# A change to a kernel

A Trainium2 kernel in raw Bass. Each change is traced through the code before it is run; then its result is given, and at the end why.

## The inputs

From the reference program:

~~~python
D_MODEL = 1024
BATCH = 1
SEQ = 1024
DEPTH = 1
DEC_BATCH = 8
DEC_SEQ = 4
PAST_LEN = 8192
PAGE_SIZE = 128
D_A = D_MODEL // 2
H_A = 4
DK = D_A // H_A
DV = D_A // H_A
D_B = D_MODEL - D_A
POOL_WINDOWS = (2, 4, 8, 16)
POOL_GROUP = D_B // len(POOL_WINDOWS)
POOL_HIST = max(POOL_WINDOWS) - 1
D_MIX = D_A + D_B
D_IN = 4 * D_A + D_B
CHUNK = 64
N_EXPERTS = 32
TOP_K = 4
D_FF = 1024
SWIGLU_LIMIT = 7.0
SWIGLU_ALPHA = 1.702
EPS = 1e-6
kernel_name = "hymba_hgrn2_pool_moe_adaln_step"
_drawn_inputs = setup_inputs
def setup_inputs(seed: int = 0) -> dict:
    key = jax.random.key(seed)
    ks = jax.random.split(key, 24)
    f32 = jnp.float32
    nrm = lambda k, shp, s: jax.random.normal(k, shp, f32) * s
    return {
        "x_prompt": nrm(ks[0], (BATCH, SEQ, D_MODEL), 1.0),
        "x_sample": nrm(ks[1], (DEC_BATCH, DEC_SEQ, D_MODEL), 1.0),
        "state_hgrn": nrm(ks[2], (DEPTH, DEC_BATCH, H_A, DK, DV), 0.5),
        "state_pool": nrm(ks[3], (DEPTH, DEC_BATCH, POOL_HIST, D_B), 1.0),
        "c_prompt": nrm(ks[4], (BATCH, D_MODEL), 1.0),
        "c_sample": nrm(ks[5], (DEC_BATCH, D_MODEL), 1.0),
        "w_ada": nrm(ks[6], (DEPTH, D_MODEL, 6 * D_MODEL), 0.5 * D_MODEL ** -0.5),
        "b_ada": nrm(ks[7], (DEPTH, 6 * D_MODEL), 0.02),
        "norm1": 1.0 + nrm(ks[8], (DEPTH, D_MODEL), 0.02),
        "norm2": 1.0 + nrm(ks[9], (DEPTH, D_MODEL), 0.02),
        "w_in": nrm(ks[10], (DEPTH, D_MODEL, D_IN), D_MODEL ** -0.5),
        "lower_bounds": nrm(ks[11], (DEPTH + 1, D_A), 0.5),
        "hgrn_norm": 1.0 + nrm(ks[12], (DEPTH, H_A, DV), 0.02),
        "w_pool": nrm(ks[13], (DEPTH, len(POOL_WINDOWS), POOL_GROUP, POOL_GROUP), POOL_GROUP ** -0.5),
        "pool_scale": 1.0 + nrm(ks[14], (DEPTH, D_B), 0.1),
        "w_out": nrm(ks[15], (DEPTH, D_MIX, D_MODEL), D_MIX ** -0.5),
        "w_router": nrm(ks[16], (DEPTH, D_MODEL, N_EXPERTS), D_MODEL ** -0.5),
        "b_router": nrm(ks[17], (DEPTH, N_EXPERTS), 0.01),
        "w_gu": nrm(ks[18], (DEPTH, N_EXPERTS, D_MODEL, 2 * D_FF), D_MODEL ** -0.5),
        "b_gu": nrm(ks[19], (DEPTH, N_EXPERTS, 2 * D_FF), 0.02),
        "w_down": nrm(ks[20], (DEPTH, N_EXPERTS, D_FF, D_MODEL), D_FF ** -0.5),
        "b_down": nrm(ks[21], (DEPTH, N_EXPERTS, D_MODEL), 0.02),
        "final_norm": 1.0 + nrm(ks[22], (D_MODEL,), 0.02),
    }
def setup_inputs(seed=0):
    import zlib
    import numpy as np
    out = dict(_drawn_inputs(seed))
    spreads = {}
    factors = {'norm1': 3.156,
     'norm2': 3.0,
     'hgrn_norm': 5.531,
     'b_router': 20.056,
     'b_gu': 8.0,
     'b_down': 42.403,
     'final_norm': 7.897}
    for name, (base, spread) in spreads.items():
        noise = np.random.default_rng([zlib.crc32(name.encode()), seed]).standard_normal(out[name].shape)
        drawn = base * np.exp(spread * noise) if base else spread * noise
        out[name] = __import__('jax').numpy.asarray(drawn.astype(out[name].dtype))
    for name, factor in factors.items():
        out[name] = (out[name] * factor).astype(out[name].dtype)
    return out
~~~

## The kernel

This version passes the check below. Parts that the changes do not touch are left out, as marked.

~~~python
from contextlib import ExitStack
import concourse.bass as bass
from concourse import mybir
F32 = mybir.dt.float32
F32R = mybir.dt.float32r
BF16 = mybir.dt.bfloat16
I32 = mybir.dt.int32
U32 = mybir.dt.uint32
ALU = mybir.AluOpType
ACT = mybir.ActivationFunctionType
AX = mybir.AxisListType.X
P = 128
# ... lines 13 to 29 left out
FF = 1024
FT = FF // P
# ... lines 32 to 65 left out
def mixing(nc, a, scratch, out, keep):
    s = Signals(nc, "mix")
    with ExitStack() as ctx:
# ... lines 69 to 143 left out
        S = sb("S", [P, HW])
# ... lines 145 to 398 left out
        def _(pe):
# ... lines 400 to 542 left out
            def project_out_sample(t):
                pe.wait_ge(s["oT"], t + 1)
                pe.wait_ge(s["pool_y"], t + 1)
                W = D // H
# ... lines 547 to 736 left out
        def _(act):
# ... lines 738 to 750 left out
            def norm_in_sample():
                act.wait_ge(s["rows_n"], 16 * (2 + NB))
                quarter = slice(NS, 2 * NS)
# ... lines 754 to 756 left out
            def split_weights(panel, units=range(KT // 2)):
# ... lines 758 to 760 left out
                for u in units:
                    act.activation(fq[:, panel, 0, 2 * u:2 * u + 2, :], raw[:, 2 * u:2 * u + 2, :], ACT.Copy).then_inc(s["fq_hi"], 1)
# ... lines 763 to 765 left out
            def high_part(n, T):
# ... lines 767 to 772 left out
                for half, bank in enumerate(turn_ps(n)):
                    act.wait_ge(s["hT_ps"], 2 * n + half + 1)
                    act.activation(dst[:, half * 4:half * 4 + 4, 0, at:at + T], bank[:, 0:4 * T].rearrange("p (k t) -> p k t", k=4), ACT.Copy).then_inc(s["h_hi"], 1)
            def high_raw(n, T):
                if n:
                    act.wait_ge(s["hT_out"], 16 * n)
                for half, bank in enumerate(turn_ps(n)):
                    act.wait_ge(s["h_lo"], 2 * n + half + 1)
                    act.activation(hTf[:, half * 4 * T:(half + 1) * 4 * T], bank[:, 0:4 * T], ACT.Copy).then_inc(s["h_raw"], 1)
# ... lines 782 to 806 left out
            def keep_v(t):
                act.wait_ge(s["v_mm"], t + 1)
                act.wait_ge(s["carried"], t + 1)
                act.activation(vx[:, :, HIST:HIST + P], X3[:, :].rearrange("p (h t) -> p h t", h=H), ACT.Copy).then_inc(s["vx"], 1)
            def keep_row():
                act.wait_ge(s["sam_mm"], 1)
                act.activation(sample["row0"], X2[:, 0:P], ACT.Copy).then_inc(s["row_s"], 1)
            def keep_v_sample(t):
                act.wait_ge(s["v_mm"], t + 1)
                act.activation(vxs[:, :, :, HIST:HIST + TS], X2[:, 0:H * NS].rearrange("p (h b t) -> p h b t", h=H, b=NB), ACT.Copy)
                act.activation(vtc, X2[:, 0:H * NS], ACT.Copy).then_inc(s["vtc"], 1)
            def keep_hist():
                act.wait_ge(s["hist_ps"], 1)
                act.activation(vxs[:, :, :, 0:HIST], X3[:, 0:H * NB * HIST].rearrange("p (h b t) -> p h b t", h=H, b=NB), ACT.Copy).then_inc(s["vx"], 1)
            def keep_i_sample():
                act.wait_ge(s["sam_mm"], 2)
                for m in range(H):
                    last = act.activation(sample["v"][0:NS, m * P:(m + 1) * P], X3[m * NS:(m + 1) * NS, 0:P], ACT.Copy)
# ... lines 825 to 830 left out
            def keep_i(t):
                act.wait_ge(s["i_mm"], t + 1)
                act.activation(v[:, :], X2[:, :], ACT.Copy).then_inc(s["v"], 1)
# ... lines 834 to 836 left out
            def k_rows(t, T, bank):
                act.wait_ge(s["kT_ps"], t + 1)
                act.activation(of(T)["kT"][0:T, :], bank[0:T, :], ACT.Copy).then_inc(s["kT"], 1)
# ... lines 840 to 847 left out
            def o_cols(t, T):
                act.wait_ge(s["oT_ps"], t + 1)
                act.activation(of(T)["mixT"][:, 0:H * T], T0[:, 0:H * T], ACT.Copy).then_inc(s["oT"], 1)
# ... lines 851 to 859 left out
            def h2_low(t, T):
                act.wait_ge(s["h2T_ps"], 2 * t + 1)
                act.activation(h2T[:, 0:4 * T], T0[:, 0:4 * T], ACT.Copy).then_inc(s["h2T_lo"], 1)
# ... lines 863 to 903 left out
            for p in range(2, EARLY):
                store_mod(p)
                act.wait_ge(s["spread"], p + 1)
                act.activation(add1[:, (p - 2) * 512:(p - 1) * 512], ada_ps[p][:, :], ACT.Copy).then_inc(s["add1"], 1)
# ... lines 908 to 968 left out
            act.activation(row_p[:, :], X2[:, :], ACT.Copy).then_inc(s["vrow"], 1)
            act.wait_ge(s["vrow_ps"], 2)
            act.activation(row_s, X0[0:NS, :], ACT.Copy).then_inc(s["vrow"], 1)
# ... lines 972 to 983 left out
        def _(dve):
# ... lines 985 to 999 left out
            def norm_in(n, T):
                col = 6 + n % 2
                invert(rs, T, col, 1, "1", n + 1)
                for half in range(2):
                    cut = slice(half * 512, (half + 1) * 512)
                    row = xs[n % 2][:, cut]
                    dve.scalar_tensor_tensor(out=row, in0=row, scalar=rs[:, col:col + 1], in1=mul1[:, cut], op0=ALU.mult, op1=ALU.mult).then_inc(s["h0"], 1)
                    dve.wait_ge(s["h0"], 2 * n + half + 1)
                    dve.tensor_tensor(row, row, add1[:, cut], ALU.add).then_inc(s["h1"], 1)
# ... lines 1009 to 1011 left out
            def norm_in_sample():
# ... lines 1013 to 1018 left out
                for half in range(2):
                    cut = slice(half * 512, (half + 1) * 512)
                    dve.scalar_tensor_tensor(out=xs_in[:, cut], in0=xs_in[:, cut], scalar=r, in1=mul_in[:, cut], op0=ALU.mult, op1=ALU.mult).then_inc(s["h0"], 1)
                    dve.wait_ge(s["h0"], 2 * TILES + half + 1)
                    dve.tensor_tensor(xs_in[:, cut], xs_in[:, cut], add_in[:, cut], ALU.add).then_inc(s["h1"], 1)
            def split_weights(panel, units=range(KT // 2)):
                raw = (w_v, w_i)[panel]
                for u in units:
                    dve.wait_ge(s["fq_hi"], panel * 4 + u + 1)
                    cut = slice(2 * u, 2 * u + 2)
                    dve.tensor_tensor(fq[:, panel, 1, cut, :], raw[:, cut, :], fq[:, panel, 0, cut, :].bitcast(F32), ALU.subtract).then_inc(s["fq_lo"], 1)
            def low(n, T):
                dst, at = part_of(n, T)
                for half, bank in enumerate(turn_ps(n)):
                    dve.wait_ge(s["h_hi"], 2 * n + half + 1)
                    cut = slice(half * 4, half * 4 + 4)
                    dve.tensor_tensor(dst[:, cut, 1, at:at + T], bank[:, 0:4 * T].rearrange("p (k t) -> p k t", k=4),
                                      dst[:, cut, 0, at:at + T].bitcast(F32), ALU.subtract).then_inc(s["h_lo"], 1)
# ... lines 1037 to 1109 left out
            def residual(t, j):
# ... lines 1111 to 1114 left out
                cut = slice(j * 512, (j + 1) * 512)
                dve.tensor_tensor(h2[:, cut], (X0, X1)[j][:, :], gate1[:, cut], ALU.mult).then_inc(s["half"], 1)
                dve.wait_ge(s["half"], 4 * t + j + 1)
                last = dve.tensor_tensor(xr[:, cut], xr[:, cut], h2[:, cut], ALU.add)
# ... lines 1119 to 1125 left out
            def residual_sample():
                W = D // H
                dve.wait_ge(s["out_mm"], 2 * TILES + 2)
                for g in range(H):
                    cut = slice(g % 2 * W, g % 2 * W + W)
                    dve.tensor_tensor(h2_s[:, g // 2, cut], L0[g * NS:(g + 1) * NS, 0:W], gate1_s[:, g // 2, cut], ALU.mult).then_inc(s["half"], 1)
# ... lines 1132 to 1149 left out
            def norm_out(t, T):
                invert(rs, T, 1, 1, "2", t + 1)
                for half in range(2):
                    cut = slice(half * 512, (half + 1) * 512)
                    dve.scalar_tensor_tensor(out=h2[0:T, cut], in0=xr[0:T, cut], scalar=rs[0:T, 1:2], in1=mul2[0:T, cut], op0=ALU.mult, op1=ALU.mult).then_inc(s["half"], 1)
                    dve.wait_ge(s["half"], 4 * t + half + 3)
                    dve.tensor_tensor(h2[0:T, cut], h2[0:T, cut], add2[0:T, cut], ALU.add).then_inc(s["h2"], 1)
# ... lines 1157 to 1263 left out
            for half in range(2):
                cut = slice(half * 512, (half + 1) * 512)
                dve.wait_ge(s["spread"], half + 1)
                dve.scalar_tensor_tensor(out=mul1[:, cut], in0=ada_ps[half][:, :], scalar=1.0, in1=n1[:, cut], op0=ALU.add, op1=ALU.mult).then_inc(s["mul1"], 1)
# ... lines 1268 to 1643 left out
def experts(nc, a, scratch, out, keep):
# ... lines 1645 to 1650 left out
    with ExitStack() as ctx:
# ... lines 1652 to 1677 left out
        gate, up = pair[:, 0:512], pair[:, 512:1024]
        act1 = sb("actm", [P, FF])
        aT = sb("aT", [P, FT, 2, P], F32R)
        y = act1
        act_t = act1[:, 512:1024]
        pg = [[ps(f"pg{u}{b}") for b in range(2)] for u in range(2)]
        py = [ps("py0"), ps("py1")]
        pt = [ps("pt0"), ps("pt1")]
# ... lines 1686 to 1704 left out
        z = [py, pg[0], pg[1], pt]
# ... lines 1706 to 1738 left out
        def part(T, u):
            return slice(None) if T == TAILS[0] else u
# ... lines 1741 to 1816 left out
                sp.wait_ge(s[f"out{j}"], 16 * (ALL // 3))
        @block.gpsimd
        def _(pool):
            def load_slots(item):
                first = field(pool, item, 2, SLOTS - ITEM - TAIL)
                pool.dma_start(idx[:, :], scratch["slots"][bass.ds(first, P), :]).then_inc(s["idx"], 16)
                for T, rows in zip(TAILS, (idx_t, idx_u)):
                    for g in range(P // T):
                        pool.dma_start(rows[g * T:(g + 1) * T, :], scratch["slots"][bass.ds(first + P, T), :]).then_inc(s["idx"], 16)
            def gather(item):
                pool.wait_ge(s["idx"], item * 112)
                pool.sem_inc(s["met"], 1)
                pool.indirect_dma_start(xg[:, :], None, scratch["h2"][:, :],
                                        bass.IndirectOffsetOnAxis(ap=idx[:, 0:1], axis=0)).then_inc(s["xg"], 16)
            def gather_tail():
                pool.indirect_dma_start(xg_t[:, :], None, scratch["h2"][:, :],
                                        bass.IndirectOffsetOnAxis(ap=idx_u[0:TAIL, 0:1], axis=0)).then_inc(s["xg_t"], 16)
            def rotate(item):
                pool.wait_ge(s["xg"], item * 16 + 16)
                pool.wait_ge(s["xg_t"], item * 16 + 16)
                pool.sem_inc(s["met"], 1)
                pool.tensor_copy(nxt[:, :], idx[:, :])
                pool.tensor_copy(nxt_t[:, :], idx_t[:, :])
                pool.tensor_copy(nxt_u[:, :], idx_u[:, :]).then_inc(s["nxt"], 1)
                pool.wait_ge(s["nxt"], item + 1)
                load_slots(item + 1)
            pool.indirect_dma_start(xg[:, :], None, scratch["h2"][:, :],
                                    bass.IndirectOffsetOnAxis(ap=idx[:, 0:1], axis=0)).then_inc(s["xg"], 16)
            gather_tail()
            for g in range(P // TAILS[0]):
                pool.dma_start(idx_t[g * TAILS[0]:(g + 1) * TAILS[0], :], scratch["slots"][P:P + TAILS[0], :]).then_inc(s["first_idx_t"], 16)
            pool.dma_start(now[:, :], scratch["slots"][0:P, :]).then_inc(s["y_out"], 32)
            pool.wait_ge(s["table"], 16)
            pool.wait_ge(s["first_idx_t"], 16 * (P // TAILS[0]))
            rotate(0)
            def head(i):
                pool.wait_ge(s["x_ps"], i * 2 + 2)
                gather(i + 1)
                pool.wait_ge(s["y_out"], i * 32 + 32)
                pool.sem_inc(s["met"], 1)
                pool.tensor_copy(now[:, :], nxt[:, :])
                pool.tensor_copy(now_t[:, :], nxt_t[:, :])
                pool.tensor_copy(now_u[:, :], nxt_u[:, :]).then_inc(s["now"], 1)
                pool.wait_ge(s["now"], i + 1)
                pool.wait_ge(s["xt_ps"], i + 1)
                pool.sem_inc(s["met"], 1)
                gather_tail()
                rotate(i + 1)
            def scatter(i, tail, done, ends):
                if tail:
                    pool.wait_ge(s["y_t"], i + 2)
                    pool.sem_inc(s["met"], 1)
                    pool.indirect_dma_start(scratch["acc"][:, :], bass.IndirectOffsetOnAxis(ap=now_u[0:tail, 1:2], axis=0),
                                            pair[0:tail, :], None, compute_op=ALU.add).then_inc(s[done], 16)
                pool.wait_ge(s["y0"], i + 2)
                pool.wait_ge(s["y1"], i + 2)
                pool.sem_inc(s["met"], 1)
                pool.indirect_dma_start(scratch["acc"][:, :], bass.IndirectOffsetOnAxis(ap=now[:, 1:2], axis=0),
                                        y[:, :], None, compute_op=ALU.add).then_inc(s[done], 16 if tail else 32)
                if ends:
                    pool.wait_ge(s["idx"], i * 112 + 224)
                    pool.sem_inc(s["met"], 1)
            def item(i, tail):
                with pool.If(field(pool, i + 1, 0, IDLE) < IDLE):
                    scatter(i, tail, "y_out", False)
                with pool.Else():
                    scatter(i, tail, "last", True)
            per_class(pool, item, head)
            pool.wait_ge(s["rows"], 32)
            for t, T in tiles[:TILES]:
                pool.wait_ge(s[f"acc{t}"], 16)
                pool.tensor_tensor(acc[t][0:T, :], acc[t][0:T, :], gate2[0:T, :], ALU.mult).then_inc(s["gated"], 1)
        @block.tensor
        def _(pe):
            def transpose_rows(item, half, bank=pt[1]):
                if half == 0:
                    pe.wait_ge(s["xg"], item * 16 + 16)
                elif bank is pt[1]:
                    pe.wait_ge(s["xlo"], item * 2 + 1)
                for c in range(4):
# ... lines 1897 to 1906 stand in the diff
                pe.matmul(py[n][:, :], aT[:, kt, 0, :], lo[q % RING][:, n, :], start=False, stop=False)
            def down_lo(kt, n):
                return pe.matmul(py[n][:, :], aT[:, kt, 1, :], hi[(GU + kt) % RING][:, n, :], start=False, stop=(kt == KT - 1))
            def tail_rows(i, T):
                pe.wait_ge(s["xg_t"], i * 16 + 16)
                pe.sem_inc(s["met"], 1)
                for kt in range(KT):
                    last = pe.transpose(pt[0][:, kt * T:(kt + 1) * T], xg_t[0:T, kt * P:(kt + 1) * P], identm[0:T, 0:T])
                last.then_inc(s["xt_ps"], 1)
            def tail_bias(T):
                W = per_group(T)
                for u in range(W // 256):
                    for g in range(P // T):
                        pe.matmul(py[u][g * T:(g + 1) * T, :], sel[:, 0:T],
                                  bgu[:, :].rearrange("e (u n) -> e u n", u=2)[:, part(T, u), g * W:(g + 1) * W], start=True, stop=False)
            def tail_up(kt, T):
                W = per_group(T)
                for u in range(W // 256):
                    for g in range(P // T):
                        last = pe.matmul(py[u][g * T:(g + 1) * T, :], xs_t[:, kt * T:(kt + 1) * T], raw[kt][:, part(T, u), g * W:(g + 1) * W],
                                         start=False, stop=(kt == KT - 1))
                return last
            def tail_act(i, T):
                pe.wait_ge(s["act_t"], i + 1)
                for c in range(per_group(T) // P):
                    last = pe.transpose(pg[0][0][:, c * P:(c + 1) * P], act_t[:, c * P:(c + 1) * P], identm[:, :])
                last.then_inc(s["aTt_ps"], 1)
            def tail_down(kt, T):
                W = per_group(T)
                g, c = kt // (W // P), kt % (W // P)
                for n in range(P // T):
                    last = pe.matmul(pg[1][0][n * T:(n + 1) * T, 0:W], aT_t(T)[:, c, g * T:(g + 1) * T],
                                     raw[KT + kt // 2][:, kt % 2, n * W:(n + 1) * W], start=(kt == 0), stop=(kt == KT - 1))
                return last
            def down_tail(i, first, T):
                for c in range(2):
                    pe.wait_ge(s[f"raw{KT + first // 2 + c}"], i * 16 + 16)
                for k in range(4):
                    last = tail_down(first + k, T)
                return last
            HEAD, FOOT = 4, 4
            def bias(i, b):
                if b == 0:
                    pe.wait_ge(s["sel"], i + 1)
                    pe.wait_ge(s["xlo"], i * 2 + 2)
                    pe.wait_ge(s["y_t"], i + 1)
                pe.wait_ge(s["up"], i * 2 + 1 + b)
                for u in range(2):
                    pe.matmul(pg[u][b][:, :], sel[:, :], bgu[:, u * FF + b * 512:u * FF + (b + 1) * 512], start=True, stop=False)
            def up_grain(i, q):
                kt, b = ORDER[q]
                pe.wait_ge(s["lo"], i * GRAINS + q + 1)
                wh, wl = hi[q % RING], lo[q % RING]
                for u in range(2):
                    pe.matmul(pg[u][b][:, :], xs[:, kt, 0, :], wh[:, u, :], start=False, stop=False)
                    pe.matmul(pg[u][b][:, :], xs[:, kt, 0, :], wl[:, u, :], start=False, stop=False)
                for u in range(2):
                    last = pe.matmul(pg[u][b][:, :], xs[:, kt, 1, :], wh[:, u, :], start=False, stop=(kt == KT - 1))
                last.then_inc(s["used"], 1)
            def down_grain(i, kt):
                pe.wait_ge(s["lo"], i * GRAINS + GU + kt + 1)
                for n in range(2):
                    down_hi(kt, n)
                if kt % 4 == 0:
                    pe.wait_ge(s["alo"], i * 2 + kt // 4 + 1)
                for n in range(2):
                    last = down_lo(kt, n)
                last.then_inc(s["used"], 1)
            def head(i):
                for q in range(HEAD):
                    if q < 2:
                        bias(i, q)
                    up_grain(i, q)
            def item(i, tail):
                if tail:
                    tail_rows(i, tail)
                else:
                    for name in ("xt_ps", "gt_mm", "aTt_ps", "yt_mm"):
                        pe.sem_inc(s[name], 1)
                for q in range(HEAD, GU):
                    if tail and q in TAILED:
                        pe.wait_ge(s["lo"], i * GRAINS + q + 1)
                    if tail and q == min(TAILED):
                        pe.wait_ge(s["xt"], i + 1)
                        pe.wait_ge(s["y0"], i + 1)
                        pe.wait_ge(s["y1"], i + 1)
                        pe.sem_inc(s["met"], 1)
                        tail_bias(tail)
                    if tail:
                        for k in TAILED.get(q, ()):
                            last = tail_up(k, tail)
                        if q == GU - 5:
                            last.then_inc(s["gt_mm"], 1)
                    up_grain(i, q)
                transpose_act(i, 0)
# ... lines 2002 to 2012 stand in the diff
                    if tail and kt == 0:
# ... lines 2014 to 2020 stand in the diff
                for kt in range(FOOT, KT - 2):
                    down_grain(i, kt)
                pe.wait_ge(s["lo"], i * GRAINS + GRAINS)
                for n in range(2):
                    for kt in (KT - 2, KT - 1):
                        down_hi(kt, n)
                        last = down_lo(kt, n)
                        if n and kt == KT - 2:
                            last.then_inc(s["used"], 1)
                    last.then_inc(s[f"y_mm{n}"], 1)
            def run_in(count):
                for k in range(count):
                    pe.matmul(pg[k % 2][1][:, 0:P], identm[:, :], identm[:, :], start=True, stop=True)
            run_in(15)
            for half in range(2):
                transpose_rows(0, half, pt[1 - half])
            run_in(10)
            pe.wait_ge(s["b_in"], 16)
            pe.wait_ge(s["table"], 16)
            per_class(pe, item, head, foot)
            for t, T in tiles:
                for g in range(1 if t == TILES else 3):
                    last = pe.matmul(ppT[t // 4][g * E:(g + 1) * E, t % 4 * P:t % 4 * P + T], pdense[0:T, t, :], identm[0:T, 0:T], start=True, stop=True)
                if t % 4 == 3 or t == TILES:
                    last.then_inc(s["pT_ps"], 1)
            def residual_rows(t, T):
                pe.wait_ge(s[f"x1{t}"], 16)
                if t == 0:
                    pe.wait_ge(s["act_end"], 1)
                if t == 1:
                    pe.wait_ge(s["pT"], 3)
                    pe.wait_ge(s["pT_lo"], 2)
                if t == 3:
                    pe.wait_ge(s["dve_end"], 1)
                if t >= 4:
                    pe.wait_ge(s["sum"], t - 3)
                for c in range(2):
                    pe.matmul(z[t % 4][c][0:T, :], identm[0:T, 0:T], x1[t][0:T, c * 512:(c + 1) * 512], start=True, stop=False)
            def bias_rows(t, T):
                if t == 0:
                    pe.wait_ge(s["bd_hi"], 1)
                    pe.wait_ge(s["bd_lo"], 1)
                if t % 4 == 0 and t < TILES:
                    pe.wait_ge(s["pT_lo"], t // 4 + 1)
                for c in range(2):
                    if t < TILES:
                        left, right = pT[t // 4][:, t % 4 * P:(t % 4 + 1) * P], bd[0:STACK, c, :]
                    else:
                        left, right = pT[2][:, :], bdown[0:E, c * 512:(c + 1) * 512]
                    last = pe.matmul(z[t % 4][c][0:T, :], left, right, start=(t == TILES), stop=True)
                last.then_inc(s["bias"], 1)
            residual_rows(*tiles[0])
            for t in range(1, TILES):
                residual_rows(*tiles[t])
                bias_rows(*tiles[t - 1])
            bias_rows(*tiles[TILES - 1])
            pe.wait_ge(s["sum"], TILES - 3)
            bias_rows(*tiles[TILES])
        @block.scalar
        def _(act):
            def split_hi(i, q):
                act.wait_ge(s[f"raw{chunk(q % GRAINS)}"], (i + q // GRAINS) * 16 + 16)
                if q >= RING:
                    wait_used(act, i, q - RING)
                act.activation(hi[q % RING][:, :, :], grain(q % GRAINS), ACT.Copy).then_inc(s["hi"], 1)
            def rows_hi(item, half, bank=pt[1]):
                act.wait_ge(s["x_ps"], item * 2 + half + 1)
                act.activation(xs[:, half * 4:half * 4 + 4, 0, :], bank[:, :].rearrange("p (k t) -> p k t", k=4), ACT.Copy).then_inc(s["xhi"], 1)
            def squash(i, b):
# ... lines 2090 to 2097 stand in the diff
                    act.wait_ge(s["xt_ps"], i + 1)
                    act.activation(xs_t[:, 0:KT * tail], pt[0][:, 0:KT * tail], ACT.Copy).then_inc(s["xt"], 1)
                for q in range(RING, GU + 3):
                    split_hi(i, q)
                if not tail:
                    for name in ("xt", "sig_t", "aT_t", "y_t"):
                        act.sem_inc(s[name], 1)
                if tail:
                    act.wait_ge(s["gate_t"], i + 1)
                    act.activation(sig[:, 0:per_group(tail)], gate[:, 0:per_group(tail)], ACT.Sigmoid, scale=ALPHA).then_inc(s["sig_t"], 1)
                squash(i, 0)
                for q in range(GU + 3, GU + 5):
                    split_hi(i, q)
                act_cols(i, 0)
                if tail:
                    act.wait_ge(s["aTt_ps"], i + 1)
                    act.activation(aT_t(tail), pg[0][0][:, 0:per_group(tail)].rearrange("p (c t) -> p c t", t=P), ACT.Copy).then_inc(s["aT_t"], 1)
                squash(i, 1)
                rows_hi(i + 1, 0)
                split_hi(i, GU + 5)
                split_hi(i, GU + 6)
                act_cols(i, 1)
                rows_hi(i + 1, 1)
                split_hi(i, GU + 7)
                if tail:
                    act.wait_ge(s["yt_mm"], i + 1)
                    T, W = tail, per_group(tail)
                    for n in range(P // T):
                        last = act.activation(pair[0:T, n * W:(n + 1) * W], pg[1][0][n * T:(n + 1) * T, 0:W], ACT.Copy)
                    last.then_inc(s["y_t"], 1)
                for q in range(RING - 2):
                    split_hi(i, GRAINS + q)
                act.wait_ge(s["y_mm0"], i + 1)
                act.wait_ge(s["y_out"], i * 32 + 32)
                act.activation(y[:, 0:512], py[0][:, :], ACT.Copy).then_inc(s["y0"], 1)
                act.wait_ge(s["y_mm1"], i + 1)
                act.activation(y[:, 512:1024], py[1][:, :], ACT.Copy).then_inc(s["y1"], 1)
                for q in range(RING - 2, RING):
                    split_hi(i, GRAINS + q)
            act.wait_ge(s["spark"], 1)
            act.sem_inc(s["y0"], 1)
            act.sem_inc(s["y_t"], 1)
            for q in range(5):
                split_hi(0, q)
            for half in range(2):
                rows_hi(0, half, pt[1 - half])
            for q in range(5, RING):
                split_hi(0, q)
            act.wait_ge(s["table"], 16)
            per_class(act, item)
            act.activation(spark[:, 1:2], spark[:, 0:1], ACT.Sqrt).then_inc(s["act_end"], 1)
            act.wait_ge(s["dve_end"], 1)
            for j in range(3):
                act.wait_ge(s["pT_ps"], j + 1)
                n, rows = (4 * P, STACK) if j < 2 else (NS, E)
                act.activation(pT[j][:, 0:n], ppT[j][0:rows, 0:n], ACT.Copy).then_inc(s["pT"], 1)
            act.wait_ge(s["bdown_g"], 1)
            act.activation(bd[0:STACK, :, :], bdown_g[0:STACK, :].rearrange("p (c n) -> p c n", c=2), ACT.Copy).then_inc(s["bd_hi"], 1)
            act.wait_ge(s["epsc"], 1)
            for t, T in tiles:
                act.wait_ge(s["sum"], t + 1)
                act.activation(sq[0:T, :], acc[t][0:T, :], ACT.Square, accum_out=ss[0:T, t:t + 1]).then_inc(s["ss"], 1)
                act.wait_ge(s["ss"], t + 1)
                act.activation(r[0:T, t:t + 1], ss[0:T, t:t + 1], ACT.Sqrt, scale=1.0 / D, bias=eps[0:T, :]).then_inc(s["root"], 1)
        @block.vector
        def _(dve):
            def split_lo(i, q):
                dve.wait_ge(s["hi"], i * GRAINS + q + 1)
                dve.tensor_tensor(lo[q % RING][:, :, :], grain(q % GRAINS), hi[q % RING][:, :, :].bitcast(F32), ALU.subtract).then_inc(s["lo"], 1)
            def rows_lo(item, half, bank=pt[1]):
                dve.wait_ge(s["xhi"], item * 2 + half + 1)
                dve.tensor_tensor(xs[:, half * 4:half * 4 + 4, 1, :], bank[:, :].rearrange("p (k t) -> p k t", k=4),
                                  xs[:, half * 4:half * 4 + 4, 0, :].bitcast(F32), ALU.subtract).then_inc(s["xlo"], 1)
# ... lines 2171 to 2177 stand in the diff
                dve.tensor_scalar(gate[:, :], pg[0][b][:, :], LIMIT, None, ALU.min).then_inc(s["gate"], 1)
                dve.tensor_scalar(up[:, :], pg[1][b][:, :], -LIMIT, LIMIT, ALU.max, ALU.min).then_inc(s["up"], 1)
                dve.wait_ge(s["sig"], i * 2 + b + 1)
                dve.wait_ge(s["now"], i + 1)
                dve.scalar_tensor_tensor(out=gate[:, :], in0=gate[:, :], scalar=now[:, 2:3].bitcast(F32), in1=sig[:, :],
                                         op0=ALU.mult, op1=ALU.mult).then_inc(s["glu"], 1)
                dve.wait_ge(s["glu"], i * 2 + b + 1)
# ... lines 2185 to 2192 stand in the diff
                up_ps = py[0][:, W:2 * W] if T == TAILS[0] else py[1][:, :]
                weight = (now_t if T == TAILS[0] else now_u)[:, 2:3].bitcast(F32)
                dve.wait_ge(s["gt_mm"], i + 1)
                dve.wait_ge(s["y_out"], i * 32 + 32)
                dve.tensor_scalar(gate[:, 0:W], gate_ps, LIMIT, None, ALU.min).then_inc(s["gate_t"], 1)
                dve.tensor_scalar(up[:, 0:W], up_ps, -LIMIT, LIMIT, ALU.max, ALU.min).then_inc(s["up_t"], 1)
                dve.wait_ge(s["sig_t"], i + 1)
                dve.wait_ge(s["now"], i + 1)
                dve.scalar_tensor_tensor(out=gate[:, 0:W], in0=gate[:, 0:W], scalar=weight, in1=sig[:, 0:W],
                                         op0=ALU.mult, op1=ALU.mult).then_inc(s["glu_t"], 1)
                dve.wait_ge(s["glu_t"], i + 1)
                dve.wait_ge(s["up_t"], i + 1)
# ... lines 2205 to 2211 stand in the diff
                if e is None:
                    e = field(dve, item, 1, E - 1)
                dve.tensor_copy(sel[:, :].unsqueeze(1), eye[:, bass.ds(e, 1)].unsqueeze(2).broadcast_to([P, 1, P])).then_inc(s["sel"], 1)
            def head(i):
                for q in range(RING, GU + 3):
                    split_lo(i, q)
            def item(i, tail):
                if tail:
                    swiglu_tail(i, tail)
                else:
                    for name in ("gate_t", "up_t", "glu_t", "act_t"):
                        dve.sem_inc(s[name], 1)
            def foot(i):
                swiglu(i, 0)
                for q in range(GU + 3, GU + 5):
                    split_lo(i, q)
                act_lo(i, 0)
                swiglu(i, 1)
                rows_lo(i + 1, 0)
                split_lo(i, GU + 5)
                split_lo(i, GU + 6)
                act_lo(i, 1)
                rows_lo(i + 1, 1)
                select(i + 1)
                split_lo(i, GU + 7)
                for q in range(RING):
                    split_lo(i, GRAINS + q)
            dve.memset(spark[:, 0:1], 0.0).then_inc(s["spark"], 1)
            dve.sem_inc(s["y1"], 1)
            dve.sem_inc(s["up"], 2)
            for j in range(PARTS):
                dve.tensor_copy(eye[j * E:(j + 1) * E, :], identm[j * E:(j + 1) * E, j * E:(j + 1) * E])
            dve.memset(eye[PARTS * E:P, :], 0.0)
            dve.memset(bgu[PARTS * E:P, :], 0.0)
            dve.engine_nop().then_inc(s["eye"], 1)
            for q in range(5):
                split_lo(0, q)
            dve.wait_ge(s["eye"], 1)
            select(0, 0)
            for half in range(2):
                rows_lo(0, half, pt[1 - half])
            for q in range(5, RING):
                split_lo(0, q)
            dve.wait_ge(s["table"], 16)
            per_class(dve, item, head, foot)
            dve.engine_nop().then_inc(s["dve_end"], 1)
            dve.memset(eps[:, :], EPS).then_inc(s["epsc"], 1)
            dve.wait_ge(s["rows"], 32)
            dve.wait_ge(s["bdown"], 48)
            dve.wait_ge(s["act_end"], 1)
            dve.wait_ge(s["dve_end"], 1)
            dve.tensor_tensor(bdown_g[0:STACK, :], bdown[0:STACK, :], gate2[0:STACK, :], ALU.mult).then_inc(s["bdown_g"], 1)
            for j in range(2):
                dve.wait_ge(s["pT"], j + 1)
                third = pT[j][2 * E:STACK, :]
                dve.tensor_tensor(third, ppT[j][2 * E:STACK, :], third.bitcast(F32), ALU.subtract).then_inc(s["pT_lo"], 1)
            dve.wait_ge(s["bd_hi"], 1)
            second = bd[E:2 * E, :, :]
            dve.tensor_tensor(second, bdown_g[E:2 * E, :].rearrange("p (c n) -> p c n", c=2), second.bitcast(F32), ALU.subtract).then_inc(s["bd_lo"], 1)
            def gated(t, T):
                dve.wait_ge(s["bias"], t + 1)
                dve.wait_ge(s["gated"], t + 1)
                for c in range(2):
                    cut = slice(c * 512, (c + 1) * 512)
                    last = dve.tensor_tensor(acc[t][0:T, cut], acc[t][0:T, cut], z[t % 4][c][0:T, :], ALU.add)
                last.then_inc(s["sum"], 1)
            def gated_sample(t, T):
                dve.wait_ge(s[f"acc{t}"], 16)
                dve.wait_ge(s["bias"], t + 1)
                for c in range(2):
                    cut = slice(c * 512, (c + 1) * 512)
                    last = dve.tensor_tensor(acc[t][0:T, cut], acc[t][0:T, cut], z[t % 4][c][0:T, :], ALU.add)
                last.then_inc(s["biased"], 1)
                dve.wait_ge(s["rows_s"], 16 * NB)
                dve.wait_ge(s["biased"], 1)
                dve.tensor_tensor(acc[t][0:T, :], acc[t][0:T, :], gate2_s[0:T, :], ALU.mult).then_inc(s["gated_s"], 1)
                dve.wait_ge(s[f"x1{t}"], 16)
                dve.wait_ge(s["gated_s"], 1)
                dve.tensor_tensor(acc[t][0:T, :], acc[t][0:T, :], x1[t][0:T, :], ALU.add).then_inc(s["sum"], 1)
            def normed(t, T):
# ... lines 2292 to 2356 left out
~~~

## The check

Each version is built for the chip and then run in the instruction-level simulator with its race detector on. The run must end, and the outputs must be finite and agree with the reference within bounds. A version can fail by a data race, a semaphore race, a deadlock, NaN or inf, wrong values, a read of memory that it has not written, or a refusal by the build. The simulator fills memory that was never written with NaN and refuses most reads of bytes that still belong to an earlier tile.

## Change 1, to the kernel above

~~~diff
--- before.py
+++ after.py
@@ -1897,10 +1897,12 @@
                     last = pe.transpose(bank[:, c * P:(c + 1) * P], xg[:, (half * 4 + c) * P:(half * 4 + c + 1) * P], identm[:, :])
                 last.then_inc(s["x_ps"], 1)
             def transpose_act(i, b):
-                pe.wait_ge(s["act"], i * 2 + b + 1)
                 for c in range(4):
+                    if c % 2 == 0:
+                        pe.wait_ge(s["act"], i * 4 + b * 2 + c // 2 + 1)
                     last = pe.transpose(pt[0][:, c * P:(c + 1) * P], act1[:, (b * 4 + c) * P:(b * 4 + c + 1) * P], identm[:, :])
-                last.then_inc(s["aT_ps"], 1)
+                    if c % 2:
+                        last.then_inc(s["aT_ps"], 1)
             def down_hi(kt, n):
                 q = GU + kt
                 pe.matmul(py[n][:, :], aT[:, kt, 0, :], hi[q % RING][:, n, :], start=(kt == 0), stop=False)
@@ -2002,11 +2004,12 @@
                 if tail:
                     tail_act(i, tail)
                 transpose_rows(i + 1, 0)
-                pe.wait_ge(s["aT"], i * 2 + 1)
+                pe.wait_ge(s["aT"], i * 4 + 1)
                 pe.wait_ge(s["y0"], i + 1)
                 pe.wait_ge(s["y1"], i + 1)
                 for kt in range(FOOT):
                     if kt == 2:
+                        pe.wait_ge(s["aT"], i * 4 + 2)
                         transpose_act(i, 1)
                     if kt == 3:
                         transpose_rows(i + 1, 1)
@@ -2014,7 +2017,7 @@
                         pe.wait_ge(s["aT_t"], i + 1)
                         down_tail(i, 0, tail)
                     down_grain(i, kt)
-                pe.wait_ge(s["aT"], i * 2 + 2)
+                pe.wait_ge(s["aT"], i * 4 + 4)
                 if tail:
                     down_tail(i, FOOT, tail).then_inc(s["yt_mm"], 1)
             def foot(i):
@@ -2090,8 +2093,10 @@
                 act.wait_ge(s["gate"], i * 2 + b + 1)
                 act.activation(sig[:, :], gate[:, :], ACT.Sigmoid, scale=ALPHA).then_inc(s["sig"], 1)
             def act_cols(i, b):
-                act.wait_ge(s["aT_ps"], i * 2 + b + 1)
-                act.activation(aT[:, b * 4:b * 4 + 4, 0, :], pt[0][:, :].rearrange("p (k t) -> p k t", k=4), ACT.Copy).then_inc(s["aT"], 1)
+                for half in range(2):
+                    k = b * 4 + half * 2
+                    act.wait_ge(s["aT_ps"], i * 4 + b * 2 + half + 1)
+                    act.activation(aT[:, k:k + 2, 0, :], pt[0][:, half * 256:(half + 1) * 256].rearrange("p (k t) -> p k t", k=2), ACT.Copy).then_inc(s["aT"], 1)
             def item(i, tail):
                 act.activation(spark[:, 1:2], spark[:, 0:1], ACT.Sigmoid)
                 if tail:
@@ -2171,7 +2176,7 @@
             def swiglu(i, b):
                 wait_used(dve, i, (GU - 4 if b == 0 else GU) - 1)
                 if b:
-                    dve.wait_ge(s["act"], i * 2 + 1)
+                    dve.wait_ge(s["act"], i * 4 + 2)
                 else:
                     dve.wait_ge(s["act_t"], i + 1)
                     dve.wait_ge(s["y_out"], i * 32 + 32)
@@ -2185,8 +2190,10 @@
                 dve.wait_ge(s["up"], i * 2 + b + 3)
                 if b:
                     dve.wait_ge(s["aTt_ps"], i + 1)
-                dve.scalar_tensor_tensor(out=act1[:, b * 512:(b + 1) * 512], in0=up[:, :], scalar=1.0, in1=gate[:, :],
-                                         op0=ALU.add, op1=ALU.mult).then_inc(s["act"], 1)
+                for half in range(2):
+                    cut = slice(half * 256, (half + 1) * 256)
+                    dve.scalar_tensor_tensor(out=act1[:, b * 512 + half * 256:b * 512 + (half + 1) * 256], in0=up[:, cut], scalar=1.0, in1=gate[:, cut],
+                                             op0=ALU.add, op1=ALU.mult).then_inc(s["act"], 1)
             def swiglu_tail(i, T):
                 W = per_group(T)
                 gate_ps = py[0][:, 0:W]
@@ -2205,7 +2212,7 @@
                 dve.scalar_tensor_tensor(out=act_t[:, 0:W], in0=up[:, 0:W], scalar=1.0, in1=gate[:, 0:W],
                                          op0=ALU.add, op1=ALU.mult).then_inc(s["act_t"], 1)
             def act_lo(i, b):
-                dve.wait_ge(s["aT"], i * 2 + b + 1)
+                dve.wait_ge(s["aT"], i * 4 + b * 2 + 2)
                 dve.tensor_tensor(aT[:, b * 4:b * 4 + 4, 1, :], pt[0][:, :].rearrange("p (k t) -> p k t", k=4),
                                   aT[:, b * 4:b * 4 + 4, 0, :].bitcast(F32), ALU.subtract).then_inc(s["alo"], 1)
             def select(item, e=None):
~~~

### Trace

1. The hunks in order.
   - `transpose_act`: the wait on `act` goes inside the `c` loop, at c = 0 and c = 2. `aT_ps` rises after c = 1 and c = 3. Touches `act1` and PSUM `pt[0]`.
   - PE `item`: the `aT` thresholds become i*4+1, i*4+2 (new, at kt == 2) and i*4+4.
   - `act_cols`: one 512-column copy becomes two 256-column copies of `pt[0]` into `aT[:, k:k+2, 0, :]`, each with its own `aT_ps` wait and `aT` increment.
   - `swiglu`, first part: for b = 1 the `act` threshold becomes i*4+2.
   - `swiglu`, last part: the write of `act1` is split into two 256-column instructions, each incrementing `act`.
   - `act_lo`: the `aT` threshold becomes i*4+b*2+2.

2. Count of `act`. Per item, `swiglu(i, 0)` and `swiglu(i, 1)` give two increments each, so four. For i = 0, the PE waits are 1, 2 for b = 0 and 3, 4 for b = 1. For i = 3 they are 13, 14, 15, 16, while the DVE has added 12 before the item. The DVE wait for b = 1, `i * 4 + 2`, is 2 at i = 0 and 14 at i = 3, which is both halves of b = 0. The DVE queue is strict FIFO by the Trainium skill's "TensorE: Matmul & The Clock Gate", and all increments come from that one engine. The no-tail branches raise `gate_t`, `up_t`, `glu_t` and `act_t`, never `act`. The counts agree.

3. Counts of `aT_ps` and `aT`. PE gives `aT_ps` values i*4 + 1..4, and ACT waits on `i * 4 + b * 2 + half + 1`: 1, 2, 3, 4 at i = 0 and 13..16 at i = 3. ACT raises `aT` after each copy. `act_lo` waits for 2 and 4 at i = 0, so both halves of the block are copied before `lo` reads it. The counts agree.

4. Does any PE read of `aT` come before its data? `down_grain(i, 0)` and `down_grain(i, 1)` read `aT[:, 0, 0, :]` and `aT[:, 1, 0, :]`, written by the copy with half = 0, k = 0, which covers kt 0 and 1. `pe.wait_ge(s["aT"], i * 4 + 1)` covers both. kt = 2 and 3 come after the wait for i*4+2. The low parts are read after `alo` >= i*2+1. kt 4 to 7 are used in `foot`, after `aT` >= i*4+4. This closes.

5. Does `transpose_act(i, 1)` overwrite `pt[0]` too early? `down_grain(i, 0)` has waited for `alo` >= i*2+1, so `act_lo(i, 0)` has read the bank, and that instruction had itself waited for both ACT copies. The first write for b = 1 is ordered after all b = 0 readers. Closed by `pe.wait_ge(s["alo"], i * 2 + kt // 4 + 1)` at kt = 0.

6. Can the new waits close a cycle? At i = 0, b = 0: DVE writes half 0 (`act` = 1), then half 1 (`act` = 2) with no wait between. PE transposes c = 0, 1, raises `aT_ps` to 1, waits for `act` 2, transposes c = 2, 3, and raises `aT_ps` to 2. ACT copies at 1 and at 2. PE then needs `aT` 1, later 2. In `item`, ACT issues `act_cols(i, 0)` before its wait on `aTt_ps`, and nothing in `act_cols` needs later PE work. The b = 1 sequence repeats this with 3 and 4. No cycle.

7. The split DVE instructions. `up[:, cut]` and `gate[:, cut]` are read after the `glu` and `up` waits, and neither half writes what the other reads. `act1[:, 512:1024]` shares bytes with `act_t`, and b = 1 still waits for `aTt_ps` before both halves. The operands are SBUF fp32 with legal slices. `aT` stays F32R, written by ACT with the same view, with k = 2 groups of 128 from 256 columns. All shapes match.

8. The bank that the two ACT copies share with the transposes. Is the copy of half 0 ordered against the transposes c = 2 and c = 3? PE side, i = 0, b = 0:
   - c = 0, 1 write `pt[0][:, 0:256]`, then `aT_ps` = 1.
   - c = 2: `pe.wait_ge(s["act"], 2)`, then a write of `pt[0][:, 256:384]`; c = 3 writes 384:512.
   
   ACT side: `act.wait_ge(s["aT_ps"], 1)`, then a read of `pt[0][:, 0:256]` on all 128 partitions, then `aT` = 1. Between the transposes c = 1 and c = 2 PE waits only for `act`, a DVE signal. No `aT` wait stands there. The ACT read starts as soon as c = 1 completes, and PE may write c = 2 and c = 3 at that time.

9. The bytes are disjoint: columns 0:256 against 256:512. Is the bank the same? `pt[0]` is written to column 511 in fp32, 2048 bytes per partition, so it fills one whole bank of 2 KiB. Both accesses span all four quadrants. The Trainium skill's "PSUM — Partial Sum Buffer" says a TensorE write and a ScalarE access in one bank and quadrant at the same time raise `PSUM_COLLISION`, also at disjoint columns, and that the guard must be by bank × quadrant, not by address. So disjoint bytes do not close this.

10. Could something indirect keep them apart? An order would need either c = 2 after `aT` = 1, or the copy after c = 3. The DVE increment `act` = 2 follows `act` = 1 directly and does not depend on ACT's copy. The copy waits for `aT_ps` 1, not 2. Neither exists. In time the two also meet: DVE needs a few hundred nanoseconds for its second half, in which PE makes c = 0 and c = 1, and ACT's copy of 256 columns then takes some hundreds more while `act` = 2 lets c = 2 start. If DVE had finished both halves early, c = 2 follows c = 1 immediately and again meets the copy.

11. Before the change, `last.then_inc(s["aT_ps"], 1)` came after c = 3, and ACT read the bank only then, so PE had left it. The same split happens at b = 1 with `aT_ps` 3 and 4, and for every item. DVE's `act_lo` still comes after both copies, so ACT against DVE on `pt[0]` stays ordered.

12. Another user of `pt[0]`: `tail_rows(i + 1, ...)` writes it after PE has passed `down_grain(i, kt)` with kt = 4, which waits for `alo` i*2+2. `transpose_rows` in the loop uses `pt[1]`. No further conflict in these.

13. Weighing. Counts, data readiness and progress all hold. Numerically the values would be right if the bank allowed both engines. The one fault is the unordered ACT read of `pt[0][:, 0:256]` beside the PE writes of `pt[0][:, 256:512]`, a PSUM bank conflict in the first item and every later one. The remaining doubt is whether the race detector judges by bank or only by bytes; the check runs with that detector on. The forecast is a bank conflict reported as a race.

Verdict before the run: it fails with a data race (chance of passing: 12 in 100).

### Result

The version failed with a data race.

~~~text
PsumBankConflict: PSUM bank conflict (core 0): Activation READ(pt0) and the earlier PE WRITE(pt0) both use PSUM bank 6, partitions 0-31, and nothing orders them: the earlier instruction is PE instruction #2751 and engine Activation is only synchronized with PE instructions through #2749.
Prior Instruction I-6146 :  PE Matmult out=[dt.float32@pt0_set+384:[[512, 128], [1, 128]]] in=[dt.float32@ident_set:[[128, 128], [1, 128]], dt.float32@actm_set+384:[[1024, 128], [1, 128]]] start_tensor_calc=True stop_tensor_calc=True is_transpose=True tile_size=(128, 128) tile_position=(0, 0)  update:S[moe_aT_ps]++1
Current Instruction I-7098 : ACT Activation wait:S[moe_aT_ps]>=R[Activation_tmp_7095] out=[dt.float32r@aT_set:[[2048, 128], [256, 2], [1, 128]]] in=[dt.float32@pt0_set:[[512, 128], [1, 256]], 0, 1, 0] func=ActivationFunctionType.Copy  update:S[moe_aT]++1
~~~

## Trying a fix

Step 8 found this fault. The PE write at `pt0_set+384`, instruction #2751, is the transpose c = 3; the Activation READ of 256 columns from `pt0` is the copy with half = 0, synchronized with PE only through #2749. Both use bank 6. The transposes c = 2, 3 must wait for that copy's `aT`.

~~~diff
--- before.py
+++ after.py
@@ -1901,4 +1901,6 @@
                     if c % 2 == 0:
                         pe.wait_ge(s["act"], i * 4 + b * 2 + c // 2 + 1)
+                    if c == 2:
+                        pe.wait_ge(s["aT"], i * 4 + b * 2 + 1)
                     last = pe.transpose(pt[0][:, c * P:(c + 1) * P], act1[:, (b * 4 + c) * P:(b * 4 + c + 1) * P], identm[:, :])
                     if c % 2:
~~~

Each first-half copy now ends before c = 2 writes the bank, for both b, and `aT_ps` still orders the second copy behind c = 3. The new risk is a cycle: ACT reaches `act_cols(i, 1)` only after `split_hi(i, GU + 6)`, which needs `used` from a grain RING earlier. PE has then finished GU + 2 grains, so RING above 4 suffices, as `range(5, RING)` suggests. No semaphore count changes. Passing is likely. Chance of passing: 91 in 100.

The patched version passed the check.

The run confirms that nothing in the patched version trips the check; it was not run on a chip. The patch cures the fault for both b. It gives up the overlap of the first copy with the transposes c = 2 and 3 and keeps both splits. `pe.wait_ge(s["aT"], i * 4 + 1)` in `item` is now redundant. The forecast's cycle argument rests on the left-out `RING` and `wait_used`; the run shows no deadlock.

## Why change 1 failed

The deciding rule is in the Trainium skill's "PSUM — Partial Sum Buffer": a guard must cover bank × quadrant, whatever columns are touched. Before the change, one `aT_ps` increment after c = 3 and one full-bank copy kept all four transposes ahead of the read.

A chip would be harmed whenever the two accesses overlap: that page reports `PSUM_COLLISION`, status 1004 and wrong reads. This kernel on a chip: not run.

The trace in hindsight. Step 8 decided it, and steps 9 and 10 closed the two escapes, disjoint bytes and an indirect order. The counts recount correctly: four `act`, four `aT_ps` and four `aT` increments per item. The durations in step 10 were estimates that no run shows, and the finding does not need them. The doubt in step 13 is settled: the detector judges by bank and partitions. The failing run did not test the counts and the progress past this first fault; the patched version keeps every count of the change and ran to its end.

To carry over. When a PSUM handoff from PE to ACT or DVE is split into parts of one bank, check that each write to that bank and quadrant is ordered against the read, either by the reader's wait or, for a write that comes later, by the writer's wait on the reader, directly or through another engine, because disjoint columns do not separate them.
